# Moving the DRAM-to-DRAM copies that seed the down-projection weight sums (P7 on the sync queue, P4 and P6 onto the scalar queue)

A Trainium2 kernel in raw Bass, reviewed for correctness before it was run.

## The reference

~~~python
import jax, jax.numpy as jnp
from jax import lax
import numpy as np
D_MODEL = 1024
BATCH = 1
SEQ = 1024
DEPTH = 1
DEC_BATCH = 8
DEC_SEQ = 4
PAST_LEN = 8192
PAGE_SIZE = 128
HEAD_DIM = 64
N_HEADS = 8
D_ATTN = N_HEADS * HEAD_DIM
D_CONV = D_MODEL - D_ATTN
CONV_WIDTH = 3
WINDOWS = (128, 512, 2048)
DILATIONS = (1, 4, 16)
MAX_WINDOW = max(WINDOWS)
Q_BLOCK = 128
D_IN = 3 * D_ATTN + 3 * D_CONV
D_FF = -(-8 * D_MODEL // (3 * 256)) * 256
RMS_EPS = 1e-6
ATTN_SCALE = HEAD_DIM ** -0.5
NEG_INF = -1e30
kernel_name = "hymba_longnet_shortconv_step"
def rms_norm(x, g):
    xf = x.astype(jnp.float32)
    y = xf * lax.rsqrt(jnp.mean(xf * xf, axis=-1, keepdims=True) + RMS_EPS)
    return (y * g.astype(jnp.float32)).astype(x.dtype)
def alibi_slopes():
    return jnp.exp2(-8.0 * jnp.arange(1, N_HEADS + 1, dtype=jnp.float32) / N_HEADS)
def _project(xn, w_in):
    b, t, _ = xn.shape
    z = xn @ w_in
    q, k, v, hc, gb, gc = jnp.split(
        z, [D_ATTN, 2 * D_ATTN, 3 * D_ATTN, 3 * D_ATTN + D_CONV, 3 * D_ATTN + 2 * D_CONV], axis=-1)
    heads = lambda a: a.reshape(b, t, N_HEADS, HEAD_DIM)
    return heads(q), heads(k), heads(v), hc, gb, gc
def _short_conv(u_ext, w_conv, t):
    acc = w_conv[0] * u_ext[:, 0:t]
    for i in range(1, CONV_WIDTH):
        acc = acc + w_conv[i] * u_ext[:, i:i + t]
    return acc
def _dilated_prompt(q, k, v, window, dilation, slopes):
    b, s, h, hd = q.shape
    nk = window // dilation
    n_sub = s // dilation
    nb = -(-n_sub // Q_BLOCK)
    lp = nb * Q_BLOCK
    def classes(a, front):
        a = a.reshape(b, n_sub, dilation, h, hd).transpose(0, 2, 1, 3, 4)
        return jnp.pad(a, ((0, 0), (0, 0), (front, lp - n_sub), (0, 0), (0, 0)))
    qb = classes(q, 0).reshape(b, dilation, nb, Q_BLOCK, h, hd)
    kidx = jnp.arange(nb)[:, None] * Q_BLOCK + jnp.arange(Q_BLOCK + nk)[None, :]
    kb = jnp.take(classes(k, nk), kidx, axis=2)
    vb = jnp.take(classes(v, nk), kidx, axis=2)
    s_qk = jnp.einsum('brnqhd,brnkhd->brnhqk', qb, kb) * ATTN_SCALE
    dist = jnp.arange(Q_BLOCK)[:, None] + nk - jnp.arange(Q_BLOCK + nk)[None, :]
    key_sub = kidx - nk
    valid = (dist >= 0)[None] & (dist <= nk)[None] & (key_sub >= 0)[:, None, :]
    bias = -slopes[:, None, None] * (dilation * dist).astype(jnp.float32)[None]
    s_qk = jnp.where(valid[None, None, :, None], s_qk + bias, NEG_INF)
    m = s_qk.max(-1)
    p = jnp.exp(s_qk - m[..., None])
    l = p.sum(-1)
    o = jnp.einsum('brnhqk,brnkhd->brnqhd', p, vb) / jnp.swapaxes(l, -1, -2)[..., None]
    def back(a):
        a = a.reshape((b, dilation, lp) + a.shape[4:])[:, :, :n_sub]
        return jnp.swapaxes(a, 1, 2).reshape((b, s) + a.shape[3:])
    return back(jnp.swapaxes(m, -1, -2)), back(jnp.swapaxes(l, -1, -2)), back(o)
def _dilated_sample(q, k_all, v_all, n_past, window, dilation, slopes):
    t = q.shape[1]
    nk = window // dilation
    j = jnp.arange(nk + 1)
    idx = n_past + jnp.arange(t)[:, None] - dilation * j[None, :]
    valid = idx >= 0
    idx = jnp.maximum(idx, 0)
    kg = k_all[:, idx]
    vg = v_all[:, idx]
    s_qk = (jnp.einsum('bthd,btjhd->bhtj', q, kg) * ATTN_SCALE
            - slopes[:, None, None] * (dilation * j).astype(jnp.float32))
    s_qk = jnp.where(valid, s_qk, NEG_INF)
    m = s_qk.max(-1)
    p = jnp.exp(s_qk - m[..., None])
    l = p.sum(-1)
    o = jnp.einsum('bhtj,btjhd->bthd', p, vg) / jnp.swapaxes(l, 1, 2)[..., None]
    return jnp.swapaxes(m, 1, 2), jnp.swapaxes(l, 1, 2), o
def _merge_branches(parts):
    m = jnp.stack([p[0] for p in parts])
    l = jnp.stack([p[1] for p in parts])
    o = jnp.stack([p[2] for p in parts])
    w = l * jnp.exp(m - m.max(0, keepdims=True))
    return (w[..., None] * o).sum(0) / w.sum(0)[..., None]
def _finish(x, attn_o, conv_o, w_out, norm_ffn_g, w_gate, w_up, w_down):
    b, t, _ = x.shape
    mix = jnp.concatenate([attn_o.reshape(b, t, D_ATTN).astype(x.dtype), conv_o], axis=-1)
    h = x + mix @ w_out
    hn = rms_norm(h, norm_ffn_g)
    return h + (jax.nn.silu(hn @ w_gate) * (hn @ w_up)) @ w_down
def _layer_prompt(x, norm_mix_g, w_in, w_conv, w_out, norm_ffn_g, w_gate, w_up, w_down):
    t = x.shape[1]
    xn = rms_norm(x, norm_mix_g)
    q, k, v, hc, gb, gc = _project(xn, w_in)
    slopes = alibi_slopes()
    qf, kf, vf = q.astype(jnp.float32), k.astype(jnp.float32), v.astype(jnp.float32)
    parts = [_dilated_prompt(qf, kf, vf, w, d, slopes) for w, d in zip(WINDOWS, DILATIONS)]
    attn_o = _merge_branches(parts)
    u = gc * hc
    u_ext = jnp.pad(u, ((0, 0), (CONV_WIDTH - 1, 0), (0, 0)))
    conv_o = gb * _short_conv(u_ext, w_conv, t)
    y = _finish(x, attn_o, conv_o, w_out, norm_ffn_g, w_gate, w_up, w_down)
    keep = min(MAX_WINDOW, t)
    return y, k[:, t - keep:], v[:, t - keep:], u_ext[:, -(CONV_WIDTH - 1):]
def _layer_sample(x, k_buf, v_buf, conv_buf, norm_mix_g, w_in, w_conv, w_out,
                  norm_ffn_g, w_gate, w_up, w_down):
    t = x.shape[1]
    xn = rms_norm(x, norm_mix_g)
    q, k, v, hc, gb, gc = _project(xn, w_in)
    slopes = alibi_slopes()
    n_past = k_buf.shape[1]
    k_all = jnp.concatenate([k_buf.astype(k.dtype), k], axis=1).astype(jnp.float32)
    v_all = jnp.concatenate([v_buf.astype(v.dtype), v], axis=1).astype(jnp.float32)
    qf = q.astype(jnp.float32)
    parts = [_dilated_sample(qf, k_all, v_all, n_past, w, d, slopes)
             for w, d in zip(WINDOWS, DILATIONS)]
    attn_o = _merge_branches(parts)
    u = gc * hc
    u_ext = jnp.concatenate([conv_buf.astype(u.dtype), u], axis=1)
    conv_o = gb * _short_conv(u_ext, w_conv, t)
    y = _finish(x, attn_o, conv_o, w_out, norm_ffn_g, w_gate, w_up, w_down)
    return y, k, v, u_ext[:, -(CONV_WIDTH - 1):]
def setup_inputs(seed: int = 0) -> dict:
    key = jax.random.key(seed)
    ks = jax.random.split(key, 16)
    f32 = jnp.float32
    n_buf = min(MAX_WINDOW, PAST_LEN)
    def nrm(k, shape, scale):
        return jax.random.normal(k, shape, f32) * scale
    return {
        'x_prompt': nrm(ks[0], (BATCH, SEQ, D_MODEL), 1.0),
        'x_sample': nrm(ks[1], (DEC_BATCH, DEC_SEQ, D_MODEL), 1.0),
        'state_attn_k': nrm(ks[2], (DEPTH, DEC_BATCH, n_buf, N_HEADS, HEAD_DIM), 1.0),
        'state_attn_v': nrm(ks[3], (DEPTH, DEC_BATCH, n_buf, N_HEADS, HEAD_DIM), 1.0),
        'state_conv': nrm(ks[4], (DEPTH, DEC_BATCH, CONV_WIDTH - 1, D_CONV), 1.0),
        'norm_mix_g': 1.0 + nrm(ks[5], (DEPTH, D_MODEL), 0.01),
        'w_in': nrm(ks[6], (DEPTH, D_MODEL, D_IN), D_MODEL ** -0.5),
        'w_conv': nrm(ks[7], (DEPTH, CONV_WIDTH, D_CONV), CONV_WIDTH ** -0.5),
        'w_out': nrm(ks[8], (DEPTH, D_ATTN + D_CONV, D_MODEL), (D_ATTN + D_CONV) ** -0.5),
        'norm_ffn_g': 1.0 + nrm(ks[9], (DEPTH, D_MODEL), 0.01),
        'w_gate': nrm(ks[10], (DEPTH, D_MODEL, D_FF), D_MODEL ** -0.5),
        'w_up': nrm(ks[11], (DEPTH, D_MODEL, D_FF), D_MODEL ** -0.5),
        'w_down': nrm(ks[12], (DEPTH, D_FF, D_MODEL), D_FF ** -0.5),
        'norm_final_g': 1.0 + nrm(ks[13], (D_MODEL,), 0.01),
    }
def reference(x_prompt, x_sample, state_attn_k, state_attn_v, state_conv, norm_mix_g, w_in,
              w_conv, w_out, norm_ffn_g, w_gate, w_up, w_down, norm_final_g):
    yp, ys = x_prompt, x_sample
    kp_l, vp_l, cp_l, ks_l, vs_l, cs_l = [], [], [], [], [], []
    for layer in range(DEPTH):
        yp, kp, vp, cp = _layer_prompt(yp, norm_mix_g[layer], w_in[layer], w_conv[layer],
                                       w_out[layer], norm_ffn_g[layer], w_gate[layer],
                                       w_up[layer], w_down[layer])
        ys, ks, vs, cs = _layer_sample(ys, state_attn_k[layer], state_attn_v[layer],
                                       state_conv[layer], norm_mix_g[layer], w_in[layer],
                                       w_conv[layer], w_out[layer], norm_ffn_g[layer],
                                       w_gate[layer], w_up[layer], w_down[layer])
        kp_l.append(kp); vp_l.append(vp); cp_l.append(cp)
        ks_l.append(ks); vs_l.append(vs); cs_l.append(cs)
    y_prompt = rms_norm(yp, norm_final_g)
    y_sample = rms_norm(ys, norm_final_g)
    new_k_prompt = jnp.stack(kp_l)
    new_v_prompt = jnp.stack(vp_l)
    new_conv_prompt = jnp.stack(cp_l)
    new_k_sample = jnp.stack(ks_l)
    new_v_sample = jnp.stack(vs_l)
    new_conv_sample = jnp.stack(cs_l)
    return (y_prompt, y_sample, new_k_prompt, new_v_prompt, new_conv_prompt,
            new_k_sample, new_v_sample, new_conv_sample)
_drawn_inputs = setup_inputs
def setup_inputs(seed=0):
    import zlib
    import numpy as np
    out = dict(_drawn_inputs(seed))
    spreads = {}
    factors = {'norm_mix_g': 3.827,
     'norm_ffn_g': 39.864,
     'norm_final_g': 30.028,
     'state_attn_k': 2.942,
     'state_attn_v': 3.572}
    for name, (base, spread) in spreads.items():
        noise = np.random.default_rng([zlib.crc32(name.encode()), seed]).standard_normal(out[name].shape)
        drawn = base * np.exp(spread * noise) if base else spread * noise
        out[name] = __import__('jax').numpy.asarray(drawn.astype(out[name].dtype))
    for name, factor in factors.items():
        out[name] = (out[name] * factor).astype(out[name].dtype)
    return out
~~~

## The kernel before

This version passed the check below.

Parts that the change does not touch are left out, as marked.

~~~python
from contextlib import ExitStack
import numpy as np
import concourse.bass as bass
from concourse import mybir
F32 = mybir.dt.float32
F32R = mybir.dt.float32r
I32 = mybir.dt.int32
I16 = mybir.dt.int16
ALU = mybir.AluOpType
ACT = mybir.ActivationFunctionType
AX = mybir.AxisListType
P = 128
D = 1024
KT = D // P
PROMPT = 1024
NB, NT = 8, 4
SAMP = NB * NT
TOK = PROMPT + SAMP
NC = 3
CH = TOK // NC
HEADS, HD = 8, 64
DA = HEADS * HD
PAST = 2048
FF = 2816
EPS = 1e-6
LN2, LN3 = float(np.log(2.0)), float(np.log(3.0))
MASKED = -1e30
FT = FF // P
HK = FT // 2
HT = TOK // 2
QC = TOK // 4
SLOPE = [2.0 ** -(h + 1) for h in range(HEADS)]
FAR = 1536
KEYS = 4 * FAR // 16 + PAST - FAR
KBLK = KEYS // P
ROW = KEYS + SAMP
HALF = ROW // 2
QK_UNITS, V_UNITS, CONV_UNITS, OUT_UNITS = 8, 4, 12, 8
# ... lines 39 to 41 left out
RING = 3
STAGE = 2
SLOTS = 2 * RING
RAWS = 4
PAIR_FIRST, PAIR_END = 6, 20
PAIRS = list(range(PAIR_FIRST, PAIR_END, 2))
QK_JOBS = QK_UNITS * NC
VT = PROMPT // P + 1
V_JOBS = 2 * VT
CONV_JOBS = CONV_UNITS * NC
IN_JOBS = QK_JOBS + V_JOBS + CONV_JOBS
def f32(ap):
    return ap.bitcast(F32)
def build(nc, xT, w, gains, taps, conv_state, state_k, state_v, yT, kT, v_out, conv_tail):
    with ExitStack() as ctx:
        def sb(name, shape, dt=F32):
            return ctx.enter_context(nc.sbuf_tensor(name, shape, dt))
        def sem(name):
            return ctx.enter_context(nc.semaphore(name))
        with nc.sbuf_tensor("qk_place", [P, KT * TOK], F32R) as qk_place:
# ... lines 62 to 69 left out
        with nc.sbuf_tensor("late", [P, 2, KT, TOK], F32) as late:
            pass
        with nc.sbuf_tensor("combo", [P, 2, 4, 4 * HT], F32R) as combo:
# ... lines 73 to 75 left out
        with nc.sbuf_tensor("early", [P, 2, 4, TOK], F32) as early:
            pass
        with nc.sbuf_tensor("combo_b", [P, 2, 2, 4 * HT], F32R) as combo_b:
# ... lines 79 to 84 left out
        with ExitStack() as ffn:
            def over(name, shape, dt=F32):
                return ffn.enter_context(nc.sbuf_tensor(name, shape, dt))
            with nc.sbuf_tensor("third", [P, 8 * HT], F32) as third:
                pass
            combo_c = over("combo_c", [P, 2, 4 * HT], F32R)
            with nc.sbuf_tensor("norms", [P, 3, 4, HT], F32) as norms:
# ... lines 92 to 96 left out
        with nc.sbuf_tensor("v_buf", [P, 2, 2048], F32) as v_buf:
# ... lines 98 to 128 left out
        MOVING = {"P1": A11, "P2": A12, "P3": S4, "P4": A22, "P5": S1, "P6": S2, "P7": S3}
# ... lines 130 to 227 left out
        ps = ctx.enter_context(nc.psum_tensor("ps", [P, 8, 512], F32))
        qk_d = nc.dram_tensor("qk_d", [QK_UNITS, 2, P, PROMPT], F32).ap()
        h_d = nc.dram_tensor("h_d", [2, P, FT, HT], F32).ap()
        t_d = nc.dram_tensor("t_d", [HK, P, 2048], F32).ap()
        res_d = nc.dram_tensor("res_d", [P, KT, TOK], F32).ap()
# ... lines 233 to 240 left out
        h_out = [[sem(f"h_out{h}{i}") for i in range(2)] for h in range(2)]
        sums_copied, sums_added, scratch_out = sem("sums_copied"), sem("sums_added"), sem("scratch_out")
        part_in_a = {n: [sem(f"{n}_in{i}") for i in range(3)] for n in ("a11", "a12", "a21", "a22")}
        down_in = [sem(f"down_in{i}") for i in range(DOWN_RAWS)]
# ... lines 245 to 368 left out
        def piece_ready(eng, name, k):
            eng.wait_ge(part_in_a[name][k // 4], 16)
        def down_blocks(x, y):
            return w[DOWN0 + HK * x:DOWN0 + HK * x + HK].rearrange("k p n -> p k n")[:, :, 512 * y:512 * y + 512]
        def sums_blocks(product):
            return t_d.rearrange("k p n -> p k n")[:, :, 512 * W_SUMS[product]:512 * W_SUMS[product] + 512]
        def out_half(product, m):
# ... lines 376 to 389 left out
        def _(sp):
# ... lines 391 to 426 left out
                sp.wait_ge(row_lo_made, j + 1)
                for x, part in enumerate((row_hi, row_lo)):
                    sp.dma_start(qk_d[n, x, :, tk], f32(part[j % OUT_RING][:, 0:m])).then_inc(rows_stored[j % OUT_RING], 16)
            for u in range(QK_UNITS):
                for j in range(NC * u, NC * u + NC):
                    n, c = QK_ORDER[j]
                    if n >= 4:
                        sp.wait_ge(row_copied, j + 1)
                        sp.dma_start(kT[n - 4][:, cols(c)],
                                     out32[:, j % OUT_RING, :]).then_inc(rows_stored[j % OUT_RING], 16)
                    if j:
                        store_parts(j - 1)
                for n in {5: (9, 10), 6: (11, 12), 7: (13,)}.get(u, (u + 4,)):
                    unit(n)
                if u in FIRST_KEYS_BEHIND:
                    sp.wait_ge(raw_lo, KT)
                    sp.wait_ge(sq_done, KT)
                    load_keys(FIRST_KEYS_BEHIND.index(u))
            store_parts(QK_JOBS - 1)
            for i in range(V_JOBS):
                j, (tt, vb) = QK_JOBS + i, divmod(i, 2)
                m = P if tt < VT - 1 else SAMP
                sp.wait_ge(val_copied, i + 1)
                sp.dma_start(v_out[tt * P:tt * P + m, 256 * vb:256 * vb + 256],
                             out32[0:m, j % OUT_RING, 0:256]).then_inc(rows_stored[j % OUT_RING], 16)
                if i == 1:
                    unit(CONV0 + 2)
                if vb and tt in SCORES_BEHIND:
                    for m in SCORES_BEHIND[tt]:
                        load_keys(m + 2)
            unit(15)
            sp.wait_ge(job_done, QK_JOBS + V_JOBS)
            load_values(0)
            load_values(1)
            for n in range(9):
                unit(16 + n)
                if n == 0:
                    sp.wait_ge(val_copied, V_JOBS)
                    sp.wait_ge(rows_stored[0], 16 * rows_stored_by(QK_JOBS - 4))
                    sp.wait_ge(rows_stored[1], 16 * rows_stored_by(QK_JOBS - 3))
                    sp.wait_ge(rows_stored[2], 16 * rows_stored_by(QK_JOBS - 2))
                    sp.wait_ge(rows_stored[3], 16 * rows_stored_by(QK_JOBS - 1))
                    load_values(2)
                    load_values(3)
                if n == 1:
                    load_keys(6)
                    load_keys(7)
                if n == 2:
                    load_values(4)
                    load_values(5)
                if n == 3:
                    load_values(6)
                if n == 4:
                    load_values(7)
                    load_values(8)
                    load_values(9)
                if n == 6:
                    load_values(10)
                    load_values(11)
                    load_values(12)
                if n == 7:
                    load_values(13)
            unit(25)
            def load_part(place_, unit_, second, arrived):
                at = 512 if second else 0
                sp.dma_start(f32(place_), qk_d[unit_, :, :, at:at + 512].rearrange("x p t -> p x t")).then_inc(arrived, 16)
            def load_queries(g):
                if g:
                    sp.wait_ge(scored, KT * (g - 1) + 4)
                load_part(st_q[0], g, False, q_first_in)
            def load_keys_first(g):
                if g >= 2:
                    sp.wait_ge(scored, KT * (g - 1))
                load_part(st_k[g % 2], 4 + g, False, k_first_in[g % 2])
            def load_second(g):
                if g:
                    sp.wait_ge(scored, KT * g if g > 1 else 5)
                load_part(st_q[1] if g else q_begin, g, True, second_in)
                load_part(k_second if g else k_begin, 4 + g, True, second_in)
            def load_pair_values(g):
                if g >= 2:
                    sp.wait_ge(pv_done, 4 * (g - 1))
                sp.dma_start(st_v[g % 2], v_out[0:PROMPT, P * g:P * g + P].rearrange("(k p) n -> p k n", p=P)
                             ).then_inc(v_in[g % 2], 16)
            for s in range(OUT_RING):
                sp.wait_ge(rows_stored[s], 16 * ROWS_STORED[s])
            sp.wait_ge(s_scored, 8)
            sp.wait_ge(s_biased, 2)
            load_queries(0)
            load_keys_first(0)
            sp.wait_ge(job_done, jobs_through(OUT0 - RING))
            load_second(0)
            load_pair_values(0)
            sp.dma_start(sums_blocks("P5"), down_blocks(0, 0)).then_inc(sums_copied, 16)
            sp.wait_ge(job_done, IN_JOBS)
            load_keys_first(1)
            load_queries(1)
            load_pair_values(1)
            load_second(1)
            load_keys_first(2)
            unit(26)
            load_pair_values(2)
            load_queries(2)
            load_second(2)
            load_keys_first(3)
            unit(27)
            load_pair_values(3)
            load_queries(3)
            load_second(3)
            unit(28)
            sp.wait_ge(turned, fills_through(STEPS - 1))
            sp.wait_ge(tail_done, 4)
            sp.dma_start(conv_tail, tail_sb[:, :, :]).then_inc(y_out, 16)
            for k in range(KT):
                sp.dma_start(res[:, k, :], xT[:, k, :]).then_inc(x_in[k], 16)
            sp.wait_ge(sums_added, 16 * 4)
            for product in ("P6", "P4"):
                sp.dma_start(sums_blocks(product), sums_blocks("P5")).then_inc(sums_copied, 16)
            sp.dma_start(sums_blocks("P7"), down_blocks(0, 1)).then_inc(sums_copied, 16)
            for u in range(OUT0 + 3 + STAGE, FFN0):
                unit(u)
            sp.wait_ge(y_out, 16)
            def load_raw(what, f):
                at, no = RAW_AT[what, f], RAW_NO[what, f]
                if no == 1 and at < STAGE:
                    sp.wait_ge(w_split, 2 * (FFN0 - STAGE + at) + 2)
                elif no > 1:
                    was, g = RAW_LOADS[at][no - 2]
                    for key in raw_used(was, g):
                        split_ready(sp, key)
                    if was == "gate" and g in PAIRS:
                        sp.wait_ge(pair_sum, pair_sums(g, "second", 3))
                sp.dma_start(raws[at], w[FFN0 + LOAD[what, f]]).then_inc(raw_in[at], 16)
            def store_hidden(h, f):
                sp.wait_ge((hidden1, hidden2)[h], f + 1)
                if f >= 2:
                    sp.wait_ge(h_out[h][f % 2], 16 * (f // 2))
                sp.dma_start(h_d[h, :, f, :].rearrange("p (x t) -> p x t", x=2), b2_of(f) if h else b1[f % 2]
                             ).then_inc(h_out[h][f % 2], 16)
            def put_away(k):
                sp.dma_start(res_d[:, k, :], res[:, k, :]).then_inc(scratch_out, 16)
            def load_hidden(name, piece):
                i, j = int(name[1]) - 1, int(name[2]) - 1
                k, n = 4 * piece, 3 if piece == 2 else 4
                f = HK * j + k
                sp.dma_start(place(HOME[name][k], n).rearrange("p (k t) -> p k t", k=n),
                             h_d[i, :, f:f + n, :]).then_inc(part_in_a[name][piece], 16)
            def load_down(n):
                s = STEP_ORDER[n]
                i, k = divmod(s, HK)
                if n >= DOWN_RAWS:
                    low_ready(sp, STEP_ORDER[n - DOWN_RAWS], 0)
                product = DOWN_PRODUCTS[i]
                if product in W_PLAIN:
                    x, y = W_PLAIN[product]
                    source = w[DOWN0 + HK * x + k][:, 512 * y:512 * y + 512]
                else:
                    source = t_d[k][:, 512 * W_SUMS[product]:512 * W_SUMS[product] + 512]
                sp.dma_start(down_words(s), source).then_inc(down_in[n % DOWN_RAWS], 16)
            for f in range(2):
                load_raw("gate", f)
                load_raw("up", f)
            load_raw("gate", 2)
            store_hidden(0, 0)
            put_away(0)
            put_away(1)
            store_hidden(1, 0)
            put_away(2)
            put_away(3)
            load_raw("up", 2)
            put_away(4)
            put_away(5)
            load_raw("gate", 3)
            store_hidden(1, 1)
            put_away(6)
            put_away(7)
            load_raw("up", 3)
            store_hidden(0, 1)
            load_raw("gate", 4)
            store_hidden(0, 2)
            store_hidden(1, 2)
            load_raw("up", 4)
            load_raw("gate", 5)
            store_hidden(0, 3)
            store_hidden(1, 3)
            load_raw("up", 5)
            sp.wait_ge(scratch_out, 16 * KT)
            load_raw("gate", 6)
            load_raw("up", 6)
            store_hidden(0, 4)
            store_hidden(1, 4)
            load_raw("up", 7)
            load_raw("gate", 7)
            for a in PAIRS:
                n = a + 2
                store_hidden(0, a - 1)
                store_hidden(1, a - 1)
                load_raw("gate", n)
                load_raw("up", n)
                if n < PAIR_END:
                    load_raw("gate", n + 1)
                load_raw("up", n + 1)
                store_hidden(0, a)
                store_hidden(1, a)
            store_hidden(0, PAIR_END - 1)
            store_hidden(1, PAIR_END - 1)
            load_raw("gate", FT - 1)
            sp.wait_ge(sub_done, SUBS * len(PAIRS))
            for k in range(KT - 2):
                sp.dma_start(res[:, k, :], res_d[:, k, :]).then_inc(x_in[k], 16)
            store_hidden(0, FT - 2)
            store_hidden(1, FT - 2)
            sp.wait_ge(sums_added, 16 * 20)
            split_ready(sp, (FT - 2, "P3"))
            split_ready(sp, (FT - 2, "P7"))
            load_down(0)
            load_down(1)
            sp.wait_ge(gate_done, GATE_NO[FT - 1, "P1"])
            load_hidden("a11", 0)
            split_ready(sp, (FT - 1, "P5"))
            load_down(2)
            split_ready(sp, (FT - 1, "P6"))
            sp.wait_ge(t_made, T_BASE[FT - 1] + 4)
            load_down(3)
            split_ready(sp, (FT - 1, "P4"))
            load_down(4)
            load_down(5)
            split_ready(sp, (FT - 1, "P3"))
            load_down(6)
# ... lines 656 to 690 left out
        def _(pool):
# ... lines 692 to 744 left out
            def add_block(product, x, y, part):
                ks = slice(3 * part, min(3 * part + 3, HK))
                pool.dma_start(sums_blocks(product)[:, ks, :], down_blocks(x, y)[:, ks, :], accum_op=ALU.add
                               ).then_inc(sums_added, 16)
            for u in range(3, OUT0):
                straight(u)
# ... lines 751 to 768 left out
            for g in range(STEPS // KT):
# ... lines 770 to 783 left out
                if g == 0:
                    pool.wait_ge(sums_copied, 16)
                add_block("P5", 0, 1, g)
                spread_reciprocals(b + 5)
# ... lines 788 to 845 left out
            straight(OUT0 + 5)
            pool.wait_ge(sums_copied, 64)
            add_block("P4", 1, 1, 0)
            straight(OUT0 + 6)
# ... lines 850 to 880 left out
            for a in PAIRS:
                part = (a - PAIR_FIRST) // 2
                for x, product in PAIR_ORDER[6:]:
                    weight_low(a + x, product)
                    if (x, product) == (0, "P5"):
                        if part == 0:
                            pool.wait_ge(sums_added, 16 * 8)
                        if 0 <= part < 4:
                            add_block("P7", 1, 1, part)
# ... lines 890 to 1454 left out
        def _(act):
# ... lines 1456 to 1484 left out
            copy(x_own[:, :, 0:SAMP], act_hi[:, :, PROMPT:TOK]).then_inc(own_copied, 1)
            act.wait_ge(raw_lo, KT)
            copy(x_own[:, :, SAMP:2 * SAMP], act_lo[:, :, PROMPT:TOK]).then_inc(own_copied, 1)
            act.wait_ge(col_put, VT)
            for j in range(QK_JOBS, QK_JOBS + V_JOBS):
                if j == QK_JOBS + V_JOBS - 2:
                    act.wait_ge(job_done, QK_JOBS + V_JOBS)
                    copy(v_low, ps[SAMP:2 * SAMP, OWN_BANK, :]).then_inc(own_copied, 1)
                    act.wait_ge(v_summed, 1)
                act.wait_ge(job_done, j + 1)
                act.wait_ge(rows_stored[j % OUT_RING], 16 * rows_stored_by(j - OUT_RING))
                if j - OUT_RING < QK_JOBS:
                    act.wait_ge(kept, kept_through(j - OUT_RING))
                i = j - QK_JOBS
                tt, vb = divmod(i, 2)
                m = P if tt < VT - 1 else SAMP
                r = r_col[0:m, tt:tt + 1]
                src = ps[0:m, IN_BANK + tt % 6, 256 * vb:256 * vb + 256]
                if tt == VT - 1:
                    src = v_low[:, 256 * vb:256 * vb + 256]
                    act.activation(v_s[:, 256 * vb:256 * vb + 256], src, ACT.Copy, scale=r).then_inc(own_copied, 1)
                act.activation(out32[0:m, j % OUT_RING, 0:256], src, ACT.Copy, scale=r).then_inc(val_copied, 1)
            def sample_exp(b):
                act.wait_ge(s_biased, b + 1)
                act.activation(s_row, s_row, ACT.Exp, scale=-1.0, bias=s_neg[:, b:b + 1],
                               accum_out=s_sum[:, b:b + 1]).then_inc(s_exped, 1)
            def sample_turned(b):
                act.wait_ge(s_turned, b + 1)
                if b:
                    act.wait_ge(s_pv, KBLK)
                copy(s_turn[:, 0:4, :], ps[:, 0, :].rearrange("p (i r) -> p i r", i=4)).then_inc(s_copied, 1)
                copy(s_turn[:, 4:7, :], ps[:, 1, 0:384].rearrange("p (i r) -> p i r", i=3)).then_inc(s_copied, 1)
                copy(s_turn[0:SAMP, 7, :], ps[0:SAMP, 1, 384:512]).then_inc(s_copied, 1)
            def conv_high(p):
                if p == 1:
                    for j in range(QK_JOBS - OUT_RING, QK_JOBS):
                        act.wait_ge(rows_stored[j % OUT_RING], 16 * rows_stored_by(j))
                act.wait_ge(b_used, NC * p + NC)
                copy(pair_hi[:, p, :], acc_c).then_inc(conv_hi, 1)
            sample_exp(0)
            sample_turned(0)
            conv_high(0)
            sample_exp(1)
            sample_turned(1)
            conv_high(1)
            conv_high(2)
            def exponential(t, h):
                x = 2 * (t % 4) + h
                act.wait_ge(biased, 2 * t + h + 1)
                act.activation(prow(t, h), prow(t, h), ACT.Exp, scale=-1.0, bias=row_neg[:, x:x + 1],
                               accum_out=row_sum[:, x:x + 1]).then_inc(exped, 1)
            def turned_copies(t):
                for f in STEP_FILLS[t]:
                    if copies(f)[0] == 0:
                        act.wait_ge(turned, f + 1)
                        if t >= 4:
                            act.wait_ge(pv_done, t // 2 - 1)
                        if t % KT == 1:
                            copy(*first_tile(f))
                        copy(*fill_tiles(f)).then_inc(act_copied, 1)
            def sums_copy(u):
                act.wait_ge(turned, SUMS_FILL[u] + 1)
                if u >= 2:
                    act.wait_ge(mix_lo, u - 1)
                copy(*fill_tiles(SUMS_FILL[u])).then_inc(act_copied, 1)
            def exponentials(t):
                exponential(t, 0)
                exponential(t, 1)
            for g in range(STEPS // KT):
                b = KT * g
                if g:
                    sums_copy(4 * g - 2)
                    turned_copies(b - 2)
                    turned_copies(b - 1)
                exponentials(b)
                exponentials(b + 1)
                if g:
                    exponentials(b + 2)
                    exponentials(b + 3)
                    turned_copies(b)
                    turned_copies(b + 1)
                    sums_copy(4 * g - 1)
                else:
                    turned_copies(b)
                    turned_copies(b + 1)
                    exponentials(b + 2)
                    exponentials(b + 3)
                    conv_high(3)
                sums_copy(4 * g)
                turned_copies(b + 2)
                turned_copies(b + 3)
                exponentials(b + 4)
                exponentials(b + 5)
                sums_copy(4 * g + 1)
                turned_copies(b + 4)
                turned_copies(b + 5)
                exponentials(b + 6)
                exponentials(b + 7)
            turned_copies(STEPS - 2)
            turned_copies(STEPS - 1)
            sums_copy(STEPS // 2 - 1)
            def square(j):
                n, c = OUT_ORDER[j]
                act.wait_ge(h_done, j + 1)
                if j >= 1:
                    act.wait_ge(h_ss, j)
                else:
                    act.wait_ge(act_copied, COPIED[0])
                    act.wait_ge(dve_copied, COPIED[1])
                act.activation(ps[:, 5, 0:QC], res[:, n, quarter(c)], ACT.Square).then_inc(h_sq, 1)
            def bank_of(f):
                return 6 if f % 2 else 2
            def keep_p1(f):
                act.wait_ge(gate_done, GATE_NO[f, "P1"])
                if f >= 2:
                    act.wait_ge(h_out[0][f % 2], 16 * (f // 2))
                copy(b1[f % 2], two_banks(bank_of(f))).then_inc(p1_kept, 1)
            def keep_u2(f):
                act.wait_ge(gate_done, GATE_NO[f, "P6"])
                if f not in PAIRED:
                    act.wait_ge(h_out[1][(f - 1) % 2], 16 * ((f - 1) // 2 + 1))
                elif f > PAIR_FIRST:
                    act.wait_ge(h_out[1][f % 2], 16 * (f // 2))
                copy(b2_of(f), two_banks(bank_of(f))).then_inc(u2_kept, 1)
            def keep_p7(f):
                act.wait_ge(gate_done, GATE_NO[f, "P7"])
                if f > 1:
                    act.wait_ge(hidden2, f - 1 if f in PAIRED else f)
                if f in PAIRED:
                    act.wait_ge(u3_made, f - PAIR_FIRST + 1)
                copy(b3_of(f), two_banks(0)).then_inc(p7_kept, 1)
            def silu_first(f):
                if f:
                    first_gate_ready(act, f)
                    act.activation(b1[f % 2], b1[f % 2], ACT.Silu).then_inc(silu1, 1)
                else:
                    act.wait_ge(gate_done, GATE_NO[0, "G1"])
                    act.wait_ge(half_spread, 2)
                    act.activation(b1[0], two_banks(6), ACT.Silu).then_inc(silu1, 1)
            def silu_second(f):
                if f:
                    second_gate_ready(act, f)
                    act.activation(b2_of(f), b2_of(f), ACT.Silu).then_inc(silu2, 1)
                else:
                    act.wait_ge(gate_done, GATE_NO[0, "G2"])
                    act.activation(b2, two_banks(0), ACT.Silu).then_inc(silu2, 1)
            def weight_high(f, product):
                free_slots(act, POS[f, product], 1 if f else 2)
                if product in ("G", "P1", "P2"):
                    raw_ready(act, "gate", f)
                elif product in ("U", "P3"):
                    raw_ready(act, "up", f)
                elif product == "A1":
                    raw_ready(act, "gate", f)
                elif product == "A4":
                    raw_ready(act, "gate", f + 1)
                elif product[0] in "AB":
                    group = "first" if product[0] == "A" else "second"
                    if product[1] in "23":
                        act.wait_ge(pair_sum, pair_sums(f, group, 2 if product[1] == "2" else 3))
                    else:
                        act.wait_ge(pair_sum, pair_sums(f + (product == "B4"), "fourth", 0))
                elif f in PAIRED and product == "P7":
                    act.wait_ge(t_made, THIRD_BASE + f - PAIR_FIRST + 1)
                elif f in PAIRED:
                    act.wait_ge(pair_sum, pair_sums(f, "t", ("P5", "P6").index(product)))
                else:
                    act.wait_ge(t_made, T_BASE[f] + ("P5", "P6", "P7", "P4").index(product) + 1)
                copy(w_hi_row[:, half_slots(f, product)], half_unit(f, product)).then_inc(half_hi, 1)
            def down_highs(s):
                i, k = divmod(s, HK)
                product, n = DOWN_PRODUCTS[i], AT[s]
                act.wait_ge(down_in[n % DOWN_RAWS], 16 * (n // DOWN_RAWS + 1))
                if s in EXTRA_NO:
                    if product == "P4":
                        act.wait_ge(tile_done, TILES[5])
                    else:
                        low_ready(act, 4 * HK - 1, 1)
                elif RING_NO[s] < SLOTS:
                    free_slots(act, DOWN_POS + RING_NO[s], 1)
                else:
                    step_through(act, RING_STEPS[RING_NO[s] - SLOTS])
                copy(down_weights(s)[0], down_words(s)).then_inc(down_high, 1)
                if product in ("P1", "P2", "P4"):
                    piece_ready(act, DOWN_FROM[product], k)
                else:
                    act.wait_ge(act_sums, BLOCK_SUMS + SUMS_NO[product, k])
                copy(down_moving(s)[0], down_source(s)).then_inc(down_high, 1)
            def half_sqrt(h):
                act.wait_ge(norm_mean, h + 1)
                act.activation(r_half[:, h, :], r_half[:, h, :], ACT.Sqrt).then_inc(norm_root, 1)
            def half_wide(h):
                act.wait_ge(norm_rec, h + 1)
                if h:
                    act.wait_ge(half_spread, h)
                for i in range(3):
                    act.activation(wide_h[:, i, :], ones[:, :], ACT.Copy, scale=r_half[:, h, i:i + 1]).then_inc(half_broad, 1)
            for j in range(COLUMNS_BEHIND + 1):
                square(j)
            half_sqrt(0)
            half_wide(0)
            for j in range(COLUMNS_BEHIND + 1, ROWS_BEHIND + 1):
                square(j)
            for k in range(4):
                combo_high(A11, y11, k, Y11_AT[k])
            square(ROWS_BEHIND + 1)
            for k in range(4):
                combo_high(A12, y12, k, Y12_AT[k])
            weight_high(0, "G")
            for j in range(ROWS_BEHIND + 2, OUT_JOBS - 2):
                square(j)
            square(OUT_JOBS - 2)
            weight_high(0, "U")
            square(OUT_JOBS - 1)
            half_sqrt(1)
            half_wide(1)
            weight_high(1, "P1")
            weight_high(1, "P2")
            silu_first(0)
            for k in range(4):
                combo_high(A21, y21, k, Y21_AT[k])
# ... lines 1706 to 2703 left out
QK_ORDER = [(n, c) for n in range(QK_UNITS) for c in range(NC)]
OUT_ORDER = [(n, c) for c in range(4) for n in (0, 1)] + [(2, c) for c in range(4)] + [
    (n, c) for h in range(2) for n in range(3, OUT_UNITS) for c in (2 * h, 2 * h + 1)]
OUT_JOBS = len(OUT_ORDER)
HALF_END = [max(j for j, (n, c) in enumerate(OUT_ORDER) if c // 2 == h) + 1 for h in range(2)]
COLUMNS_BEHIND, ROWS_BEHIND = HALF_END[0] + 1, HALF_END[0] + 3
RSTD_BANK = [6, 0]
HALF_TILES = [0, P, QC - P]
CONV_RING = 5
OUT_RING = 4
IN_BANK = 2
OWN_BANK = IN_BANK + (VT - 1) % 6
STEPS = 4 * KT
FIRST_KEYS_BEHIND = [1, 2]
SCORES_BEHIND = {1: (0, 1), 5: (2, 3)}
LATE_SCORES_BEHIND = {3: (4, 5), 11: (6, 7)}
VALUES_BEHIND = {3: (0, 1, 2), 11: (3, 4, 5, 6), 18: (7, 8, 9), 22: (10, 11, 12), 25: (13,)}
VALUE_ROOM = [0, 1, 2, 3, 0, 1, 2, 0, 1, 4, 0, 1, 4, 0]
VALUES_LOADED = [16, 16, 32, 32, 32, 32, 48, 48, 48, 80, 64, 64, 112, 80]
VALUES_GONE = [0, 0, 0, 0, 1, 2, 3, 5, 6, 7, 8, 9, 10, 11]
PRODUCTS = ["P1", "P2", "P6", "P7", "P5", "P4", "P3"]
FIRST_GATES = [(0, "G1"), (0, "U1"), (1, "P1"), (1, "P2"), (0, "G2"), (0, "U2"), (1, "P7"), (2, "P1"), (1, "P4"), (1, "P6"),
               (2, "P2"), (1, "P5"), (2, "P7"), (2, "P6"), (1, "P3"), (2, "P5"), (2, "P4"), (2, "P3")]
FIRST_POS = {(0, "G"): 0, (0, "U"): 2, (1, "P1"): 4, (1, "P2"): 5, (1, "P7"): 10, (2, "P1"): 11, (1, "P4"): 6, (1, "P6"): 7,
             (2, "P2"): 8, (1, "P5"): 9, (2, "P7"): 12, (2, "P6"): 13, (1, "P3"): 14, (2, "P5"): 15, (2, "P4"): 16, (2, "P3"): 17}
SUB_SLOTS = {"1": ("p1", "p2"), "2": ("p6", "p7"), "3": ("p5", "p4"), "4": ("p3",)}
SUB_ORDER = [p for name in "1234" for p in SUB_SLOTS[name]]
SUBS = 2 * len(SUB_ORDER)
BLOCK_LOWS = {"p7": 1, "p5": 2, "p6": 3, "p3": 4}
PAIR_ORDER = [(0, "P1"), (1, "P1"), (0, "A1"), (0, "P6"), (0, "A2"), (1, "P6"), (0, "A3"), (0, "P7"), (0, "A4"), (0, "P5"),
              (0, "B1"), (1, "P7"), (0, "B2"), (1, "P5"), (0, "B3"), (0, "P3"), (0, "B4"), (1, "P3")]
PRODUCTS_AHEAD = ["P1", "P2", "P6", "P7", "P5", "P4"]
PAIRED = range(PAIR_FIRST, PAIR_END)
ORDER = FIRST_GATES + [(f, n) for f in range(3, PAIR_FIRST) for n in PRODUCTS] + [(a + x, n) for a in PAIRS for x, n in PAIR_ORDER] + [
    (f, n) for f in range(PAIR_END, FT) for n in PRODUCTS]
LOADS = [(what, f) for f in range(FT) for what in ("gate", "up")]
LOAD = {what: i for i, what in enumerate(LOADS)}
DOWN0 = FFN0 + len(LOADS)
RAW_AT = {(what, f): (2 * f + x) % 3 for f in range(PAIR_FIRST) for x, what in enumerate(("gate", "up"))}
# ... lines 2743 to 2745 left out
RAW_LOADS = [[what for what in RAW_AT if RAW_AT[what] == at] for at in range(RAWS)]
RAW_NO = {what: i + 1 for loads in RAW_LOADS for i, what in enumerate(loads)}
GATED = {f: i + 1 for i, f in enumerate((1, 2, 3, 4, 5, 20, 21))}
THIRD_BASE = 4 * (PAIR_FIRST - 1)
T_BASE = {f: 4 * (i - 1) + (len(PAIRED) if f >= PAIR_END else 0) for f, i in GATED.items()}
BLOCK_SUMS, FIRST_PARTS = 16, 32
POS, GATE_NO, HI_NO, LO_NO, GATE_AT, SUB_AT = {}, {}, {}, {}, {}, {}
DVE_LOWS = [(2, "P2"), (1, "P5"), (2, "P7"), (2, "P6")]
# ... lines 2754 to 2784 left out
DOWN_POS = lay_out()
DOWN_PRODUCTS = ["P1", "P6", "P5", "P3", "P2", "P7", "P4"]
CHAIN_STARTS = ["P1", "P2", "P7"]
DOWN_STEPS = len(DOWN_PRODUCTS) * HK
LAST_STEP = DOWN_STEPS - HK
DOWN_RAWS = 8
POOL_STEPS = 6
FIRST_SUMS = 3
DOWN_FROM = {"P1": "a11", "P6": "a11", "P5": "s1", "P3": "s1", "P2": "a12", "P7": "a21", "P4": "a22"}
W_PLAIN = {"P1": (0, 0), "P3": (1, 1), "P2": (1, 0)}
W_SUMS = {"P5": 0, "P7": 1, "P4": 2, "P6": 3}
MINUS = ["P5", "P3", "P7"]
HOME = {"a11": [("a", i) for i in range(8, 19)],
# ... lines 2798 to 2801 left out
EXTRA = [(("a", 8), ("a", 10)), (("a", 12), ("a", 14)), (("a", 16), ("a", 0)), (("a", 2), ("b", 11)), (("b", 13), ("a", 18))]
SUMS_NO = {(n, k): 3 * k + x for k in range(HK) for n, x in (("P5", 1), ("P7", 2), ("P6", 3))}
SUMS_NO.update({("P3", k): 3 * HK + k + 1 for k in range(HK)})
SPLIT = ["P2", "P4"]
TILES = [4 * (i + len([n for n in DOWN_PRODUCTS[:i] if n in SPLIT])) for i in range(len(DOWN_PRODUCTS))]
EXTRA_NO = {HK * i + SLOTS + e: e for i in (4, 6) for e in range(len(EXTRA))}
RING_STEPS = [x for x in range(DOWN_STEPS) if x not in EXTRA_NO]
RING_NO = {x: r for r, x in enumerate(RING_STEPS)}
# ... lines 2810 to 2817 left out
STEP_ORDER = step_order()
AT = {x: n for n, x in enumerate(STEP_ORDER)}
PUTS_BEHIND = {25: 1, 36: 2, 47: 3, 69: 5}
LATE_BEHIND = {48: [(0, 0)], 54: [(0, 1)], 49: [(0, 2), (0, 3)], 75: [(1, 0)], 70: [(1, 1)], 76: [(1, 2)], 71: [(1, 3)]}
PARTS_BEHIND = {61: [0, 1], 62: [2, 3]}
PART_PUT = [TILES[4], TILES[4] + 4, TILES[6], TILES[6] + 4]
COLUMN_BANK, ROW_BANK = [0, 0, 2], [2, 4, 6, 2]
# ... lines 2825 to 2832 left out
MADE = [(n, k) for n in ("y11", "y12", "y21", "y22", "s3") for k in range(4)] + [
# ... lines 2834 to 2836 left out
FIRST_LOWS = {"P7": 16, "P6": 20, "P5": 24, "P3": 28}
OUT_BANKS = 4
# ... lines 2839 to 2854 left out
ROWS_STORED = [rows_stored_by(j) for j in sorted(range(QK_JOBS + V_JOBS - OUT_RING, QK_JOBS + V_JOBS), key=lambda j: j % OUT_RING)]
# ... lines 2856 to 2887 left out
FILLS, STEP_FILLS, SUMS_FILL = fills()
# ... lines 2889 to 2900 left out
COPIED = [sum(1 for f in range(len(FILLS)) if copied_by(f) == by) for by in range(2)]
# ... lines 2902 to 2927 left out
def kernel(x_prompt, x_sample, state_attn_k, state_attn_v, state_conv, norm_mix_g, w_in, w_conv, w_out,
# ... lines 2929 to 2946 left out
    args = [nc.dram_tensor(f"in_{n}", v.shape, F32, kind="ExternalInput").ap() for n, v in arrays.items()]
    args += [nc.dram_tensor(f"out_{n}", s, F32, kind="ExternalOutput").ap() for n, s in outs.items()]
# ... lines 2949 to 2960 left out
~~~

## The change

The sums of `w_down` blocks for the fast-multiplication products are built in `t_d`: plain copies seed each sum, then accumulating DMAs from GpSimd finish it. The change takes the wait on the P5 sum and the P4 and P6 seed copies out of the sync queue, where they stood ahead of the last output-projection weights. The P7 seed depends only on an input, so it is issued earlier, during attention. The P4 and P6 seeds, which copy the finished P5 sum, go out from ScalarE after its fourth output-projection square.

~~~diff
--- before.py
+++ after.py
@@ -533,17 +533,14 @@
             load_pair_values(3)
             load_queries(3)
             load_second(3)
             unit(28)
+            sp.dma_start(sums_blocks("P7"), down_blocks(0, 1)).then_inc(sums_copied, 16)
             sp.wait_ge(turned, fills_through(STEPS - 1))
             sp.wait_ge(tail_done, 4)
             sp.dma_start(conv_tail, tail_sb[:, :, :]).then_inc(y_out, 16)
             for k in range(KT):
                 sp.dma_start(res[:, k, :], xT[:, k, :]).then_inc(x_in[k], 16)
-            sp.wait_ge(sums_added, 16 * 4)
-            for product in ("P6", "P4"):
-                sp.dma_start(sums_blocks(product), sums_blocks("P5")).then_inc(sums_copied, 16)
-            sp.dma_start(sums_blocks("P7"), down_blocks(0, 1)).then_inc(sums_copied, 16)
             for u in range(OUT0 + 3 + STAGE, FFN0):
                 unit(u)
             sp.wait_ge(y_out, 16)
             def load_raw(what, f):
@@ -1591,8 +1588,12 @@
                 else:
                     act.wait_ge(act_copied, COPIED[0])
                     act.wait_ge(dve_copied, COPIED[1])
                 act.activation(ps[:, 5, 0:QC], res[:, n, quarter(c)], ACT.Square).then_inc(h_sq, 1)
+                if j == 3:
+                    act.wait_ge(sums_added, 16 * 4)
+                    for product in ("P4", "P6"):
+                        act.dma_start(sums_blocks(product), sums_blocks("P5")).then_inc(sums_copied, 16)
             def bank_of(f):
                 return 6 if f % 2 else 2
             def keep_p1(f):
                 act.wait_ge(gate_done, GATE_NO[f, "P1"])
~~~

## The check

The check is the build for the chip, then a run in the instruction-level simulator with its race detector on. The run must end, and the outputs must be finite and agree with the reference within bounds. The ways it can end:

A. it passes
B. a data race: two accesses to the same memory (SBUF, PSUM or DRAM) that nothing orders, a PSUM bank conflict among them
C. a semaphore race: a wait that different increments can meet, or an increment or clear that is not ordered with a wait and can change what the wait sees
D. deadlock or hang: instructions wait on each other for ever, whether the build finds the cycle, the simulator stops, or the run times out
E. NaN or inf turns up in an output or on the way
F. wrong values: finite, but they differ from the reference by more than the check allows
G. a read of memory that was never written or still holds another tile's data, or an access out of bounds
H. the build refuses the kernel: no space, an operand or instruction that the hardware rules do not allow, or a check of the builder such as low-precision accumulation
I. the chip stops the program with an error

## The review, before the run

**Counts on `sums_copied`.** Four copies still increment it by 16: P5, P7, P4 and P6, for a total of 64. `square` runs once per output job and `j == 3` occurs once, so P4 and P6 are issued once each. `pool.wait_ge(sums_copied, 64)` needs all four full completions. The new order P5, P7, P4, P6 across two queues therefore cannot let it through early.

**The earlier wait, `pool.wait_ge(sums_copied, 16)` at `g == 0`.** This place deserves the least trust. P7 no longer follows `sp.wait_ge(sums_added, 16 * 4)`, so something else must keep its increment from meeting this wait in place of P5's.
- Before the new P7 copy, SP has passed `load_pair_values(3)` (`pv_done` >= 8) and `load_second(3)` (`scored` >= 24).
- After the g = 0 wait, Pool runs `spread_reciprocals(b + 5)`. Attention cannot have finished its second group and scored its third without that.
- `unit(28)` should also wait for an older weight unit to be split, which is Pool work.
- The exact consumer of the spread is not shown, but the distance is two groups. P4 and P6 come after four completed P5 adds, which Pool issues after the wait.

**`sums_added`.** ScalarE waits for 64. The P5 adds at g = 0..3 supply exactly 4 × 16. The next increments are the P4 adds, which Pool issues only after `sums_copied` reaches 64, and that needs ScalarE's own copies. No other increment can satisfy this wait. Later thresholds (16*8, 16*20) keep their totals.

**DRAM `t_d`.**
- P5, P7, P4 and P6 use columns 0, 512, 1024 and 1536, each 512 wide. P7 may now be in flight beside the P5 accumulations, but the bytes are disjoint. The old code already had P6, P4 and P7 in flight together in the same interleaved layout.
- P4 and P6 read P5 after all four adds have landed, covering k slices 0:3, 3:6, 6:9 and 9:11. Nothing writes P5 afterwards.
- Adds into P4 and P7 follow the wait for 64 in Pool order. `load_down` reads after `sums_added` reaches 320.
- P7's source is the input `w`. No earlier user of the P7 columns is visible.

**Deadlock.**
- Pool at 64 now waits for ScalarE to pass `square(3)`. That needs `h_done` >= 4 and `h_ss` >= 3, that is, output jobs 0..3. `OUT_ORDER` starts with n = 0, 1, so these use units 24 and 25 only, already loaded and split.
- Pool stands just after `straight(OUT0 + 5)`. Unit 29 reuses unit 24's place, so Pool probably reaches the wait after jobs 0..6. Nothing beyond the wait, such as `straight(OUT0 + 6)`, feeds jobs 0..3.
- ScalarE's wait for 64 on `sums_added` depends on Pool's g = 3 add, issued inside the attention loop. The SWDGE completions need nothing from ScalarE.
- The `x_in` loads precede unit 29 on SP, so `h_done` can proceed.

**Ordering lost on SP.** SP no longer waits on `sums_added` before `unit(29)` to `unit(31)`. Those carry their own weight-split waits on Pool work behind the attention loop. `res` was already loaded before the removed wait. The first FFN raw loads still follow the units, `y_out` and the `w_split` waits, so no buffer visibly relied on the removed wait.

**Legality and numerics.** ScalarE may issue a plain DRAM-to-DRAM fp32 copy through HWDGE. The DMA page of the Trainium skill restricts only accumulate and cast to GpSimd, and the accumulating adds stay there. Each copy has a 128-row outer dimension and 11 × 512 floats per row, about 88 runs per DMA engine, far below the limit. The arithmetic is unchanged. The square into PSUM bank 5 keeps its waits.

What remains open is the unseen chain for P7's increment, unseen Pool work after the wait, and a detector that treats interleaved DRAM rows coarsely.

Chances: A 82%, B 5%, C 6%, D 4%, E 0.5%, F 1%, G 0.5%, H 0.5%, I 0.5%.

Forecast: A

## The result

The version passed the check. It also gave the right result on a Trainium2 chip.

## An earlier try

An earlier version of this change failed with a semaphore race:

~~~text
SemaphoreRace: Pool (I-1016) waits for semaphore $133 sums_copied >= 16, which can be met by SP (I-308) (incremented it to 16) and also by SP (I-317) (incremented it to 32): on hardware the wait may pass after either.
~~~

From that version to this one:

~~~diff
--- before.py
+++ after.py
@@ -517,30 +517,30 @@
             sp.wait_ge(job_done, jobs_through(OUT0 - RING))
             load_second(0)
             load_pair_values(0)
             sp.dma_start(sums_blocks("P5"), down_blocks(0, 0)).then_inc(sums_copied, 16)
             sp.wait_ge(job_done, IN_JOBS)
             load_keys_first(1)
             load_queries(1)
             load_pair_values(1)
             load_second(1)
-            sp.dma_start(sums_blocks("P7"), down_blocks(0, 1)).then_inc(sums_copied, 16)
             load_keys_first(2)
             unit(26)
             load_pair_values(2)
             load_queries(2)
             load_second(2)
             load_keys_first(3)
             unit(27)
             load_pair_values(3)
             load_queries(3)
             load_second(3)
             unit(28)
+            sp.dma_start(sums_blocks("P7"), down_blocks(0, 1)).then_inc(sums_copied, 16)
             sp.wait_ge(turned, fills_through(STEPS - 1))
             sp.wait_ge(tail_done, 4)
             sp.dma_start(conv_tail, tail_sb[:, :, :]).then_inc(y_out, 16)
             for k in range(KT):
                 sp.dma_start(res[:, k, :], xT[:, k, :]).then_inc(x_in[k], 16)
             for u in range(OUT0 + 3 + STAGE, FFN0):
                 unit(u)
             sp.wait_ge(y_out, 16)
             def load_raw(what, f):
~~~

## Which parts matter

Each of these was run through the same check:

- the change without its part at lines 537 to 537 (from `sp.wait_ge(turned, fills_through(STEPS - 1))`) of the kernel before: deadlocked ("DeadlockException: Deadlock detected! / simulate(): machine quiescent with 5 timeline(s) still parked — deadlock: /   core 0 I-1199: parked on SemWait { wait: SyncWait { sync_type: semaphore, id: 133, ant_name: Some("sums_copied"), wait_mode: sem_ge_imm, wait_value: Some(64), wait_reg: None }, receive_overhead_ns: 8 }")
- the change without its part at lines 542 to 545 (from `sp.wait_ge(sums_added, 16 * 4)`) of the kernel before: failed with a data race ("RaceCondition: Single-core race (core 0) / WRITE(t_d) without proper synchronization with prior op WRITE(t_d) that updates sums_copied to 32, but this WRITE only waited on sums_copied >= 16. Both are SDMA packets (numbered per (queue, engine) ring, over the whole run, in the order their producers registered them): prior is packets on HWDGE queue of SP (qSPDynamicHW) engines 0,1,2,3,4,5,6,7,8,9,10,11,12,13,14,15 (#164 on engine 0); current is packets on HWDGE queue of SP (qSPDynamicHW) engines 0,1,2,3,4,5,6,7,8,9,10,11,12,13,14,15 (#176 on engine 0): same")
- the change without its part at lines 1595 to 1595 (from `def bank_of(f):`) of the kernel before: deadlocked ("DeadlockException: Deadlock detected! / simulate(): machine quiescent with 5 timeline(s) still parked — deadlock: /   core 0 I-1200: parked on SemWait { wait: SyncWait { sync_type: semaphore, id: 133, ant_name: Some("sums_copied"), wait_mode: sem_ge_imm, wait_value: Some(64), wait_reg: None }, receive_overhead_ns: 8 }")

## Why

The riskiest place is Pool's wait at `g == 0`, `pool.wait_ge(sums_copied, 16)`. It is meant to be met by the P5 copy alone. P7 increments the same semaphore, and SP does not itself wait for P5's copy to land, so something else must prove, before the P7 copy is issued, that Pool has passed that wait or that P5's copy has landed.

The earlier try decides this. There P7 stood right after `load_second(1)`. The largest `scored` value SP had waited for by then was 5, from `scored, KT * g if g > 1 else 5`. The checker reported that `sums_copied >= 16` "can be met by SP (I-308) (incremented it to 16) and also by SP (I-317) (incremented it to 32)". The DMA engines page of the Trainium skill gives the mechanism. A DMA's engines post their increments separately, so a second DMA on the same semaphore can fill the count before the first has landed. Pool's P5 add could then start on a half-copied block.

In this version P7 follows `unit(28)`. In between, SP passes `load_pair_values(2)` and `(3)` (`pv_done` of 4, then 8) and `load_second(2)` and `(3)` (`scored` of 16, then 24). It also passes `unit(26)` to `unit(28)`. Pool runs `spread_reciprocals(b + 5)` after its wait, so at least that call for step 5, and Pool's later groups, lie behind it. The pass shows that the longer chain orders P7 after the wait or after the P5 increment that it counts. Which link is the first to do so is not shown: no run tried a place between the two.

The second place is the total, `pool.wait_ge(sums_copied, 64)`, which needs exactly P5, P7, P4 and P6.
- Without the new P7 line the total stops at 48.
- Without the two ScalarE copies it stops at 32.
- Both runs deadlocked on `sums_copied` with value 64.
- With the old SP copies kept beside the new ones, the run failed with a data race. The prior write is the one that takes `sums_copied` to 32, which is the early P7. Counting one packet per DMA, the conv tail, eight `res` loads, P6, P4 and the old P7 bring #164 to #176. That fits P7's columns being written twice.

So the deletion on SP and the insertions belong together.

The third place is the read of the finished P5 sum. ScalarE waits for `act.wait_ge(sums_added, 16 * 4)`. The four trips of the attention loop add k slices 0:3, 3:6, 6:9 and 9:11, so 64 means that every part has landed. The next adds that are printed stand behind Pool's wait for 64, which needs ScalarE's copies first, so no other printed increment can meet this wait. A wait for `16 * 3` would leave one add unordered with the copies (not run).

The fourth place is progress. In Pool's order the four P5 adds come first, then `straight(OUT0 + 5)`, the wait for 64 and `straight(OUT0 + 6)`. In ScalarE's order the copies come after the square of `j == 3`. That square needs `h_done` of 4, and output jobs 0 to 3 use only n = 0 and 1. Pool's wait therefore depends on ScalarE, and whatever ScalarE needs from Pool up to its copies precedes that wait in Pool's code, or the run could not have ended. If the copies hung on a late job, such as job 18, the first with n = 6, they could need weights that Pool prepares only after its wait. That would close a cycle (not run; the body of `straight` is left out).

Within `t_d`, the four products occupy separate 512-column strips. The Pool adds to P4 and P7 come after the wait for 64, so the seeds have landed before anything accumulates onto them.

## On a chip

The version gave the right result on a Trainium2 chip as well, so nothing in the simulator pass was contradicted. One chip run does not try every completion order of the sync, scalar and GpSimd DMAs. By the DMA engines page they share 16 engines that finish independently, so safety across orders rests on the semaphore counts in the code.

## The review in hindsight

The forecast was right. The deciding step was to name `pool.wait_ge(sums_copied, 16)` as the place of least trust and to look for what now orders P7 after it. The earlier try failed on exactly that wait. The review computed the SP waits ahead of the new P7 place correctly (`pv_done` of 8, `scored` of 24), and its count of 64 matches both deadlocked runs.

One step is weaker than its wording. "Attention cannot have finished its second group and scored its third without that" is stated flatly, while a later bullet admits that the exact consumer of the spread is not shown. The pass supports the conclusion, but not that particular link.

## What to carry to other kernels

When a DMA that increments a shared semaphore moves earlier, list every lower wait on that semaphore and find what proves, before the DMA is issued, that each one has passed or that the increments it counts have landed; a later place in the issuing queue may be ordered where an earlier one is not. Count the increments again after a move between queues. A missing copy here hung the wait for the total, and keeping the old copies beside the new ones gave a data race. Write out the moved wait and its counterpart in code order on both engines, and check whether either needs work standing behind the other.
